# A change to a kernel

A Trainium2 kernel in raw Bass. Each change is traced through the code before it is run; then its result is given, and at the end why.

## The inputs

From the reference program:

~~~python
D_MODEL = 1024
BATCH = 1
SEQ = 256
DEPTH = 2
N_META = 16
EPS = 1e-6
GATE_CLAMP = 1.0 - 1e-6
CONV_DIM = D_MODEL // 2
CONV_K = 31
MLA_HEADS = D_MODEL // 128
Q_RANK = D_MODEL // 4
KV_RANK = D_MODEL // 8
NOPE_DIM = 64
ROPE_DIM = 32
V_DIM = 64
QK_DIM = NOPE_DIM + ROPE_DIM
ROPE_BASE = 10000.0
Q_BLOCK = 128
HGRN_HEADS = D_MODEL // 256
HGRN_DK = 128
HGRN_DV = (D_MODEL // 2) // HGRN_HEADS
HGRN_CHUNK = 64
D_FF = 4 * D_MODEL
N_BRANCH = 3
SPLIT_SIZES = (
    2 * CONV_DIM,
    Q_RANK,
    KV_RANK,
    ROPE_DIM,
    HGRN_HEADS * HGRN_DK,
    HGRN_HEADS * HGRN_DK,
    HGRN_HEADS * HGRN_DV,
    HGRN_HEADS * HGRN_DV,
    N_BRANCH * D_MODEL,
)
SPLIT_POINTS = tuple(int(s) for s in np.cumsum(SPLIT_SIZES)[:-1])
N_IN = int(sum(SPLIT_SIZES))
DEEPNORM_ALPHA = (2.0 * DEPTH) ** 0.25
DEEPNORM_BETA = (8.0 * DEPTH) ** -0.25
LN_EPS = 1e-5
N_ATTN_HEADS = 8
REL_BUCKETS = 32
REL_MAX_DIST = 2048
A_HEADS = 8
A_HEAD_DIM = D_MODEL // 16
A_BLOCK = 128
def setup_inputs(seed=0):
    out = dict(first_inputs(seed))
    for name, value in second_inputs(seed + 1).items():
        if name != "x":
            out[name + "_2"] = value
    return out
def setup_inputs(seed=0):
    import zlib
    import numpy as np
    out = dict(_drawn_inputs(seed))
    spreads = {}
    factors = {'conv_ln_b': 4.386,
     'q_a_norm_g': 3.512,
     'q_norm_g': 3.492,
     'k_norm_g': 3.84,
     'rel_bias_2': 4.632,
     'ab_conv_2': 2.825,
     'ab_head_norm_2': 34.105,
     'c_gate_b_2': 8.0,
     'c_cmp_pos_2': 4.663,
     'moe_br_g_2': 7.07,
     'moe_br_e_2': 26.068}
    for name, (base, spread) in spreads.items():
        noise = np.random.default_rng([zlib.crc32(name.encode()), seed]).standard_normal(out[name].shape)
        drawn = base * np.exp(spread * noise) if base else spread * noise
        out[name] = jnp.asarray(drawn.astype(out[name].dtype))
    for name, factor in factors.items():
        out[name] = (out[name] * factor).astype(out[name].dtype)
    return out
~~~

## The kernel

This version passes the check below. Parts that the changes do not touch are left out, as marked.

~~~python
from contextlib import ExitStack
import numpy as np
import concourse.bass as bass
from concourse import mybir
F32 = mybir.dt.float32
F32R = mybir.dt.float32r
I32 = mybir.dt.int32
ALU = mybir.AluOpType
ACT = mybir.ActivationFunctionType
AX = mybir.AxisListType
D = 1024
KT = D // 128
# ... lines 13 to 15 left out
T = SEQ + N_META
TOK1 = [(0, 128), (128, 128), (256, T - 256)]
TP = 288
# ... lines 19 to 21 left out
HEADS = 8
NOPE, ROPE, QK, VD = 64, 32, 96, 64
# ... lines 24 to 28 left out
ALPHA = (2.0 * DEPTH) ** 0.25
# ... lines 30 to 36 left out
NEG = -1e30
# ... lines 38 to 45 left out
def feature_chunks(w):
    k, m = w.shape
    return w.reshape(k // 128, 128, m // 128, 128).transpose(2, 1, 0, 3).reshape(m // 128, 128, k)
# ... lines 49 to 53 left out
def padded(a):
    out = np.zeros((a.shape[0], 128, CHUNK), np.float32)
    out[:, :, : a.shape[2]] = a
    return out
def weight_stream(i):
    out = []
    for l in range(DEPTH):
        w = i["w_in"][l]
        at = np.cumsum([0, 1024, 256, 128, 32, 512, 512, 512, 512, 3072])
        conv, cq, ckv, rope, hq, hf, hi, hg, gate = (w[:, at[j] : at[j + 1]] for j in range(9))
# ... lines 64 to 78 left out
        f1, f2 = feature_chunks(i["w_ff1"][l]), feature_chunks(i["w_ff2"][l]).reshape(KT, 128, 4, 1024)
        for half in range(2):
            out += [f1[FH * half : FH * half + FH], f2[:, :, 2 * half : 2 * half + 2].transpose(0, 2, 1, 3).reshape(-1, 128, 1024)]
    w = i["ab_w_in_2"][0]
    part = lambda j: w[:, 512 * j : 512 * j + 512]
    out += [feature_chunks(part(0)), feature_chunks(part(1)), token_chunks(part(2))]
    out += [feature_chunks(part(3)), feature_chunks(part(4)), token_chunks(part(5)), feature_chunks(part(6))]
    out += [feature_chunks(i["ab_w_out_2"][0])]
    moe = lambda l: experts(i["moe_w_gate_2"][l], i["moe_w_up_2"][l], i["moe_w_down_2"][l])
    out += [moe(0)]
    w = i["c_w_in_2"][0]
    kv = w[:, D : D + 1536].reshape(D, 3, 2, 256)
# ... lines 91 to 100 stand in the diff
    for e in range(NEXP):
        out += [token_chunks(gate[e]), token_chunks(up[e]), down[e].reshape(4, 128, 1024)]
    return np.concatenate(out, axis=0)
def layout(widths):
    at, out = 0, {}
# ... lines 106 to 122 left out
        at, n = PARAMS[name]
# ... lines 124 to 149 left out
        at = PARAMS[f"rbias{l}"][0]
# ... lines 151 to 164 left out
        at, n = CONSTS[name]
# ... lines 166 to 185 left out
    put("eps", np.tile([EPS, LN_EPS], (128, 1)))
# ... lines 187 to 191 left out
    def __call__(self, ins, sem=None):
        sem = sem or self.step
# ... lines 194 to 200 left out
        self.slot, self.turn, self.before, self.last = [], [], [], {}
# ... lines 202 to 208 left out
        before = self.last.get(slot)
# ... lines 210 to 221 left out
        self.splits, self.split, self.next, self.paused = splits, split, 0, False
# ... lines 223 to 234 left out
        self.psum, self.full, self.free = psum, full, free
        self.next, self.uses, self.of = 0, [0] * 8, {}
    def take(self, pe, key, bank=None):
        if bank is None:
            bank, self.next = self.next, (self.next + 1) % 8
        n = self.uses[bank]
        self.uses[bank] = n + 1
        assert key not in self.of, key
        self.of[key] = (bank, n)
        if n:
            pe.wait_ge(self.free[bank], n)
        return self.psum[:, bank, :]
# ... lines 247 to 256 left out
    def await_read(self, eng, key):
        b, n = self.of[key]
        eng.wait_ge(self.free[b], n + 1)
def build_program(nc, stream, params, consts, x_in, out, scratch):
    n_chunks = stream.shape[0] // 128
    with ExitStack() as ctx:
        def sb(name, *shape, dtype=F32, stack=ctx):
            return stack.enter_context(nc.sbuf_tensor(name, [128, *shape], dtype))
        sems = {}
        def sem(name):
            if name not in sems:
                sems[name] = ctx.enter_context(nc.semaphore(name))
            return sems[name]
# ... lines 270 to 276 left out
        RS = sb("RS", TP)
        MU = sb("MU", TP)
        psum = ctx.enter_context(nc.psum_tensor("psum", [128, 8, 512], F32))
        SM = sb("SM", 264)
# ... lines 281 to 284 left out
        with ExitStack() as phase:
            MIX = sb("MIX", KT, T, stack=phase)
            GATE1 = sb("GATE1", KT, T, stack=phase)
            HN = sb("HN", KT, T, stack=phase)
            GATES = [sb("GATE0", KT, T, stack=phase), GATE1]
            BIAS_C = sb("BIAS_C", HEADS, 256, stack=phase)
            BIAS_A = sb("BIAS_A", HEADS, 256, stack=phase)
            region = sb("region", size, stack=phase)
        with ExitStack() as parts:
# ... lines 294 to 306 left out
            with ExitStack() as phase:
# ... lines 308 to 310 left out
                XG_HI, XG_LO = (sb(f"XG_{p}", KT, 384, dtype=F32R, stack=phase) for p in ("HI", "LO"))
# ... lines 312 to 326 left out
        def at_region(*shape):
            n = int(np.prod(shape))
            v = region[:, used[0] : used[0] + n]
            used[0] += n
            assert used[0] <= region.shape[1], (used[0], region.shape)
            if len(shape) == 2:
                return v.rearrange("p (a b) -> p a b", a=shape[0])
            if len(shape) == 3:
                return v.rearrange("p (a b c) -> p a b c", a=shape[0], b=shape[1])
            return v
# ... lines 337 to 355 left out
        KH = at_region(HEADS, T)
# ... lines 357 to 362 left out
        AQ = at_region(KT, 256)
        AK = at_region(KT, 256)
        AV = at_region(2, 512)
        BV = at_region(2, 512)
        BIN = at_region(8, 259)
        BC = at_region(8, 256)
        SBO = at_region(4, 256)
        YAB = at_region(KT, 256)
        ROWS = SQ[:, :2048].rearrange("p (r t) -> p r t", r=8)
        COLS = at_region(16)
        P = [GATES[1][:, :, :].rearrange("p k t -> p (k t)")[:, 512 * j : 512 * j + 512].rearrange("p (i t) -> p i t", i=2) for j in range(4)]
        P += [MIX[:, :, :].rearrange("p k t -> p (k t)")[:, 512 * j : 512 * j + 512].rearrange("p (i t) -> p i t", i=2) for j in range(2)]
        PT = [at_region(384) for _ in range(4)]
# ... lines 376 to 383 stand in the diff
        BLK = [b.rearrange("p (i n) -> p i n", i=32) for b in (at_region(960), MIX[:, :, :].rearrange("p k t -> p (k t)")[:, :960])]
        CHID = BC
        def par(name, rows=128):
            at, n = PARAMS[name]
            return PAR[:rows, at : at + n]
        def cst(name, lo=0, n=None, rows=128):
            at, w = CONSTS[name]
            return CST[:rows, at + lo : at + lo + (w if n is None else n)]
        def ones(k, m):
            return cst("ones", 0, m, k)
        ident = lambda k: cst("ident", 0, k, k)
        HT = XT[:, :, N_META:T]
        LOGITS = SQ[:20, 2048:2304]
        banks = Banks(psum, [sem(f"bank_full{b}") for b in range(8)], [sem(f"bank_free{b}") for b in range(8)])
        arrived = [sem(f"weights_arrived{s}") for s in range(ROUTED_RING)]
        w_used, split_hi, split_lo, split_used = (sem(n) for n in ("weights_used", "split_hi", "split_lo", "split_used"))
# ... lines 400 to 406 left out
        def _(pe):
# ... lines 408 to 411 left out
            def mm(dst, w, x, start=True, stop=True, done=None):
                if isinstance(w, tuple):
                    mm(dst, w[0], x[0], start, False)
                    mm(dst, w[0], x[1], False, False)
                    mm(dst, w[1], x[0], False, stop, done)
                    return
                ins = nc.tensor.matmul(dst, w, x, start=start, stop=stop, skip_group_check=True)
                if done is not None:
                    ins.then_inc(done, 1)
                    filled(done)
                elif state["release"]:
                    ins.then_inc(state["release"].pop(0), 1)
            def turn(dst, src, k, done=None):
                ins = nc.tensor.transpose(dst, src, ident(k))
                if done is not None:
                    ins.then_inc(done, 1)
                    filled(done)
            def columns(w, lo, n):
                return tuple(p[:, lo : lo + n] for p in w) if isinstance(w, tuple) else w[:, lo : lo + n]
            def chunk(split=False, routed=None):
                n = state["n"]
                splits.place(routed)
                state["n"] += 1
                state["release"] += [state["held"]] if state["held"] is not None else []
                state["held"] = split_used if split else w_used
                if split:
                    i = len(splits.chunks)
                    splits.chunks.append(n)
                    pe.wait_ge(split_lo, i + 1)
                    return W_HI[:, i % SPLIT, :], W_LO[:, i % SPLIT, :]
                pe.wait_ge(arrived[splits.slot[n]], 16 * splits.turn[n])
                return ring_slot(n)
            def take(*key, bank=None):
                dst = banks.take(pe, key, bank)
                keys[banks.filled(key).name] = key
                return dst, banks.filled(key)
# ... lines 448 to 681 left out
            def a_scores(h):
# ... lines 683 to 685 left out
                rows = slice(64 * (h % 2), 64 * (h % 2) + 64)
# ... lines 687 to 689 left out
            def turn_probs(key, ready, count, p):
                pe.wait_ge(sem(ready), count)
                dst, done = take(*key)
                for i, s, b in ((0, 0, 0), (1, 0, 128), (1, 1, 256)):
                    turn(dst[:, b : b + 128], p[:, i, 128 * s : 128 * s + 128], 128, done if s else None)
# ... lines 695 to 752 left out
            def router_rows(l):
                pe.wait_ge(sem("router_scaled"), l + 1)
                dst, done = take("router_rows", l, bank=2)
                for k in range(KT):
                    if k == KT - 1:
                        mm(dst[:20, :256], par(f"router{l}")[:, 20 * k : 20 * k + 20], ht(k), False, True, done)
                    else:
                        w = par(f"router{l}")[:, 20 * k : 20 * k + 20]
                        ins = nc.tensor.matmul(dst[:20, :256], w, ht(k), start=k == 0, stop=False, skip_group_check=True)
                        ins.then_inc(sem("router_read"), 1)
                pe.wait_ge(sem("before"), l + 1)
# ... lines 764 to 787 left out
            def again(*key):
                return banks.tile(key), banks.filled(key)
# ... lines 790 to 833 left out
            def total(l, q):
                return banks.tile(("moe", l, "total", q)), banks.filled(("moe", l, "total", q))
            def wide_down(l, e, c):
# ... lines 837 to 841 left out
                hi, lo = hidden_parts[e]
# ... lines 843 to 845 left out
            def rows(l, part, e, c):
# ... lines 847 to 854 left out
            def rows_turn(l, e):
                banks.await_read(pe, ("moe", l, "up", e))
# ... lines 857 to 859 left out
            def rows_down(l, e, c):
# ... lines 861 to 863 left out
                if c == 0:
                    banks.await_read(pe, ("moe", l, "turned", e))
# ... lines 866 to 868 left out
            def scatter(l, s):
                for m in range(KT):
                    if m % 4 == 0:
                        banks.await_read(pe, ("moe", l, "rows", s, m // 4))
# ... lines 873 to 891 left out
            def c_in():
# ... lines 893 to 897 left out
                    project(("c_k", j), x_parts, 256)
                tokens(("c_v",), x_tok, TOK2)
                at = PARAMS["wcg"][0]
                for i in range(2):
                    dst, done = take("c_gate", i)
# ... lines 903 to 936 stand in the diff
                    for key in (("c_q", 7), ("c_k", 3)):
                        banks.await_read(pe, key)
                for i in range(2):
# ... lines 940 to 964 stand in the diff
                for b in range(2):
                    banks.await_read(pe, ("c_turned", h, b))
# ... lines 967 to 974 stand in the diff
                    steps[name](*args)
                splits.marks["step", name, *args] = (len(splits.chunks), state["n"])
            splits.known = frozenset(splits.chunks)
            assert state["n"] == n_chunks, (state["n"], n_chunks)
        def bc(ap, shape):
            return ap.to_broadcast(shape)
        SCALE_MLA = QK ** -0.5
        QUERY_SCALE, QUERY_MINUS = (RT[:, 24 * j : 24 * j + 24].rearrange("p (i h) -> p i h", i=3) for j in range(2))
# ... lines 983 to 985 left out
        def _(act):
            lane = Lane(act, sem("scalar_step"))
            def split(s, n):
                act.wait_ge(arrived[splits.slot[n]], 16 * splits.turn[n])
# ... lines 990 to 992 left out
            follow = Follower(splits, split)
            def fn(dst, src, f, sem_=None, **kw):
                lane(nc.scalar.activation(dst, src, f, **kw), sem_)
            def fn_free(dst, src, f, key, **kw):
                nc.scalar.activation(dst, src, f, **kw).then_inc(banks.freed(key), 1)
                banks.await_read(act, key)
                follow(key)
            def wait_bank(*key):
                return banks.await_(act, key)
            def evacuate(key, dst, n=T, f=ACT.Copy, rows=128, **kw):
                fn_free(dst, wait_bank(*key)[:rows, :n], f, key, **kw)
# ... lines 1004 to 1007 left out
            def start():
                act.wait_ge(sem("lower_bound_args"), 1)
                fn(ST[:, 8:16], ST[:, 8:16], ACT.Exp, sem("lower_bound_exps"))
# ... lines 1011 to 1014 left out
            def store_bias():
                banks.await_read(act, ("bucket_bias",))
                act.dma_start(scratch, MIX[:HEADS, 0:2, :].rearrange("p a b -> p (a b)")[:, :384]).then_inc(sem("bias_stored"), 16)
                act.wait_ge(sem("bias_stored"), 16)
            def norm(r):
                if r == 0:
                    act.wait_ge(sem("x_loaded"), 16)
                for k in range(KT):
# ... lines 1023 to 1026 left out
                    fn(SQ[:, T * k : T * k + T], XT[:, k, :], ACT.Square, sem("norm_squares"))
# ... lines 1028 to 1046 left out
            def mla_in(l):
                for j in range(2):
                    src = wait_bank("cq", l, j)
                    fn(SQ[:, T * (4 + j) : T * (5 + j)], src[:, :T], ACT.Square, sem("latent_squares") if j else None)
# ... lines 1051 to 1223 left out
            def x_high(tiles):
                for k in tiles:
                    fn(X_HI[:, k, :], HT[:, k, :], ACT.Copy, sem("x_hi"))
            def x_tok_high(l, i):
                for h in range(2):
                    fn(XK_HI[:, i, 512 * h : 512 * h + 512], wait_bank("x_tok", l, i, h), ACT.Copy, sem("x_tok_hi"))
            def abreast(l, *step):
                follow.to(min(splits.marks["step", step[0], l, *step[1:]][0] + SPLIT - 1, splits.first["moe", l, "last"] + 1))
            def moe_lead(l):
# ... lines 1233 to 1239 left out
                for i in range(2):
                    act.wait_ge(sem("group_max"), l + 1)
                    s = RT[:, 56 + 4 * i : 60 + 4 * i]
                    fn(s, RT[:, 20 * i : 20 * i + 4], ACT.Exp, sem("group_exps"), bias=RT[:, 42 + i : 43 + i], accum_out=RT[:, 44 + i : 45 + i])
                act.wait_ge(sem("top_gap"), l + 1)
                fn(RT[:, 46:48], RT[:, 46:48], ACT.Exp, sem("top_exps"))
# ... lines 1246 to 1270 left out
            def rows(l, part, e, c):
# ... lines 1272 to 1274 left out
            def rows_turn(l, e):
                abreast(l, "rows_turn", e)
                fn(HS_HI[:, :, :], wait_bank("moe", l, "turned", e)[:, :].rearrange("p (c n) -> p c n", c=4), ACT.Copy, sem("rows_hi"))
            def rows_down(l, e, c):
                if (e % GROUP, c) == (GROUP - 1, 3):
                    abreast(l, "rows_down", e, c)
                    s = e // GROUP - 1
                    for h in range(2):
                        src = wait_bank("moe", l, "rows", s, h)[:, :].rearrange("p (c n) -> p c n", c=4)
                        fn(slot_rows(XG_HI, s)[:, 4 * h : 4 * h + 4, :], src, ACT.Copy, sem("rows_out_hi"))
            def moe_done(l):
                follow.to(splits.first["moe", l, "last"] + 1)
                follow.ceilings.pop(0)
            def c_in():
                for j in range(4):
                    evacuate(("c_src", j), BIN[:, j, :256], 256)
                for j in range(8):
                    evacuate(("c_q", j), AQ[:, j, :], 256, scale=C_SCALE)
                for j in range(4):
                    evacuate(("c_k", j), AK[:, j, :], 256)
                follow(("c_v", "chunks"))
                for i in range(2):
# ... lines 1297 to 1348 stand in the diff
        @block.vector
        def _(dve):
            lane = Lane(dve, sem("vector_step"))
            def split(s, n):
                dve.wait_ge(split_hi, s + 1)
                lane(nc.vector.tensor_tensor(W_LO[:, s % SPLIT, :], ring_slot(n), W_HI[:, s % SPLIT, :].bitcast(F32), ALU.subtract), split_lo)
            follow = Follower(splits, split)
            def tt(dst, a, b, op, done=None):
                lane(nc.vector.tensor_tensor(dst, a, b, op), done)
            def ts(dst, a, s1, s2, op0, op1=None, done=None):
                ins = nc.vector.tensor_scalar(dst, a, s1, s2, op0) if op1 is None else nc.vector.tensor_scalar(dst, a, s1, s2, op0, op1)
                lane(ins, done)
# ... lines 1361 to 1364 left out
            def wait_bank(*key):
                return banks.await_(dve, key)
            def free(ins, *key):
                ins.then_inc(banks.freed(key), 1)
                banks.await_read(dve, key)
                follow(key)
# ... lines 1371 to 1383 left out
            def start():
# ... lines 1385 to 1392 left out
                tt(ST[:, 12:16], l1, ST[:, 16:20], ALU.subtract, sem("lower_bound_args"))
# ... lines 1394 to 1415 left out
            def norm(r):
# ... lines 1417 to 1421 left out
                for k in range(KT):
                    stt(HN[:, k, :], XT[:, k, :], g[:, k : k + 1], RS[:, :T], ALU.mult, ALU.mult, sem("normed"))
# ... lines 1424 to 1542 left out
            def key_spread(l, lo):
                if lo == 0:
                    dve.wait_ge(sem("keys_turned"), l + 1)
                for h in range(lo, lo + 4):
                    src = wait_bank("head_root", l, h)
                    ins = nc.vector.scalar_tensor_tensor(KH[:QK, h, :], KH[:QK, h, :], par(f"kn{l}", QK), src[:QK, :T], ALU.mult, ALU.mult)
                    free(ins, "head_root", l, h)
            def query_roots(l):
                src = wait_bank("query_roots", l)
                for i, (_, n) in enumerate(TOK1):
                    at = slice(HEADS * i, HEADS * i + HEADS)
                    ts(QUERY_SCALE[:n, i, :], src[:n, at], SCALE_MLA, None, ALU.mult)
                    ins = nc.vector.tensor_scalar(QUERY_MINUS[:n, i, :], src[:n, at], -SCALE_MLA, None, ALU.mult)
# ... lines 1556 to 1559 left out
            def att_scores(l, h):
                s = 16 * (h % 3)
                for i, (lo, n) in enumerate(TOK1):
# ... lines 1563 to 1565 left out
                    ins = nc.vector.tensor_tensor_reduce(P2[h % 3][:n, i, : lo + n], src[:n, : lo + n], cst("causal", 256 - lo, lo + n)[:n, :],
# ... lines 1567 to 1626 left out
            def a_scores(h):
                s = 32 + 16 * (h % 2)
                for i in range(2):
# ... lines 1630 to 1632 left out
                    ins = nc.vector.tensor_tensor_reduce(P[h % 2][:, i, : 128 * i + 128], src[:, : 128 * i + 128], BIAS_A[:, h, 128 - 128 * i :],
# ... lines 1634 to 1691 left out
            def c_split(h):
# ... lines 1693 to 1699 left out
            def layer_norm(r):
# ... lines 1701 to 1713 left out
                ins = nc.vector.tensor_tensor(LOGITS[:, :], src[:20, :256], RS[:20, :256], ALU.mult)
# ... lines 1715 to 1804 left out
            def wide_hidden(l, e, q):
                at = slice(2 * q, 2 * q + 2)
                hi, lo = hidden_parts[e]
                src = wait_bank("moe", l, "up", e, q)[:, :].rearrange("p (j n) -> p j n", j=2)
                banks.await_read(dve, ("moe", l, "gate", e, q))
                free(nc.vector.tensor_tensor(HE[:, at, :], src, SGM[:, at, :], ALU.mult), "moe", l, "up", e, q)
                tt(HE[:, at, :], HE[:, at, :], bc(GB[:, e : e + 1, :], [128, 2, 256]), ALU.mult)
                split_tile(hi[:, at, :], lo[:, at, :], HE[:, at, :], sem("hidden"))
            def rows(l, part, e, c):
                if (part, c) == ("up", 3):
                    abreast(l, "rows", part, e, c)
                    src = wait_bank("moe", l, "up", e)
                    banks.await_read(dve, ("moe", l, "gate", e))
                    g = e - GROUP
                    free(nc.vector.scalar_tensor_tensor(HS[:, :], src[:, :], SLOTG[:, g : g + 1], SGB[:, :], ALU.mult, ALU.mult), "moe", l, "up", e)
            def rows_turn(l, e):
                abreast(l, "rows_turn", e)
                dve.wait_ge(sem("rows_hi"), (NEXP - GROUP) * l + e - GROUP + 1)
                src = wait_bank("moe", l, "turned", e)[:, :].rearrange("p (c n) -> p c n", c=4)
                free(nc.vector.tensor_tensor(HS_LO[:, :, :], src, HS_HI[:, :, :].bitcast(F32), ALU.subtract), "moe", l, "turned", e)
            def rows_down(l, e, c):
                if (e % GROUP, c) == (GROUP - 1, 3):
                    abreast(l, "rows_down", e, c)
                    s = e // GROUP - 1
                    for h in range(2):
                        dve.wait_ge(sem("rows_out_hi"), 6 * l + 2 * s + h + 1)
                        src = wait_bank("moe", l, "rows", s, h)[:, :].rearrange("p (c n) -> p c n", c=4)
                        hi, lo = (slot_rows(tile, s)[:, 4 * h : 4 * h + 4, :] for tile in (XG_HI, XG_LO))
                        free(nc.vector.tensor_tensor(lo, src, hi.bitcast(F32), ALU.subtract), "moe", l, "rows", s, h)
            def split_x(r, tiles=range(KT)):
# ... lines 1835 to 1838 left out
            def split_y(k):
                split_tile(X_HI[:, k, :], X_LO[:, k, :], YAB[:, k, :], sem("x_split"))
# ... lines 1841 to 1869 left out
            def moe_done(l):
                follow.to(splits.first["moe", l, "last"] + 1)
                for q in range(4):
                    src = wait_bank("moe", l, "total", q)[:, :].rearrange("p (k n) -> p k n", k=2)
                    x = HT[:, 2 * q : 2 * q + 2, :]
                    ins = nc.vector.scalar_tensor_tensor(x, x, ALPHA, src, ALU.mult, ALU.add)
                    free(ins, "moe", l, "total", q)
                follow.ceilings.pop(0)
            def blocks(s):
                for g in range(2):
                    banks.await_read(dve, ("c_src", 2 * s + g))
                pos = par("pos")
                for g in range(2):
                    x = BIN[:, 2 * s + g, :256].rearrange("p (c r) -> p r c", r=16)
                    for a in range(2):
                        pv = pos[:, 32 * s + 16 * a : 32 * s + 16 * a + 16, None]
# ... lines 1886 to 1903 stand in the diff
                    for b in range(2):
                        c = s + 2 * (b + 1) + i
                        ins = nc.vector.tensor_tensor_reduce(P[2 * (h % 3) + b][:, i, :n], src[:, n * b : n * b + n], BIAS_C[:, h, 256 - n :],
                                                             1.0, NEG, ALU.add, ALU.max, SM[:, c : c + 1])
                        if b:
# ... lines 1909 to 1960 stand in the diff
        @block.gpsimd
        def _(pool):
            lane = Lane(pool, sem("gpsimd_step"))
            def start():
                for l in range(DEPTH):
# ... lines 1966 to 1979 left out
            def hgrn_args(l, i):
# ... lines 1981 to 1988 left out
                lane(nc.gpsimd.tensor_tensor(qq, bc(b[:, None, :, :], shape), bc(ref, shape), ALU.subtract), None if i else sem("decay_args"))
                if i:
                    kk = d[:, 1024 : 1024 + 4 * lo].rearrange("p (h s) -> p h s", h=4)
                    lane(nc.gpsimd.tensor_tensor(kk, bc(HB[:, :, lo : lo + 1], [128, 4, lo]), HB[:, :, :lo], ALU.subtract), sem("decay_args"))
# ... lines 1993 to 1997 left out
            def ab_in():
                banks.await_(pool, ("aq", 0))
                lane(nc.gpsimd.memset(BIN[:, :, 0:3], 0.0), sem("b_padding"))
# ... lines 2001 to 2005 left out
        def _(sp):
# ... lines 2007 to 2057 left out
def schedule():
# ... lines 2059 to 2086 left out
    s += [("split_x", -1), ("ab_in",), ("a_scores", 0)]
# ... lines 2088 to 2092 left out
    s += [("b_taps", HEADS - 1), ("if_in",), ("b_conv",), ("b_gates",), ("bv_in",), ("gate_rows",), ("b_scores", 0), ("bo_in", 0)]
    for h in range(H4 - 1):
        s += [("b_norm_weights", h), ("b_scores", h + 1), ("bo_in", h + 1), ("b_turn", h)]
        s += [("bo_gates",)] if h == H4 - 2 else []
        s += [("b_values", h)]
    s += [("b_norm_weights", H4 - 1), ("b_mean", 0), ("b_turn", H4 - 1), ("y_chunks",), ("b_var", 0), ("b_root", 0), ("split_a",), ("b_recip", 0)]
# ... lines 2099 to 2111 stand in the diff
        s += [("layer_norm", 2 * l + 1)]
    return s
def kernel(**inputs):
    from concourse import bacc, mybir as _mybir
    from concourse.bass_utils import run_bass_kernel_spmd
    i = {k: np.asarray(v) for k, v in inputs.items()}
    tokens = np.concatenate([i["meta"], i["x"][0]], axis=0)
    arrays = {
        "weights": np.ascontiguousarray(weight_stream(i).reshape(-1, CHUNK)),
        "params": parameters(i),
        "consts": constants(),
        "x": np.ascontiguousarray(tokens.T.reshape(KT, 128, T).transpose(1, 0, 2)),
# ... lines 2124 to 2132 left out
~~~

## The check

Each version is built for the chip and then run in the instruction-level simulator with its race detector on. The run must end, and the outputs must be finite and agree with the reference within bounds. A version can fail by a data race, a semaphore race, a deadlock, NaN or inf, wrong values, a read of memory that it has not written, or a refusal by the build. The simulator fills memory that was never written with NaN and refuses most reads of bytes that still belong to an earlier tile. The race detector takes semaphore waits and drains, with what follows from them, as order. Queue order serves between TensorE's matmuls and transposes, except in the row-tile case below; on another engine it does not order a compute instruction's write after an earlier compute instruction's read, whatever the distance. It also counts as data races, when nothing orders them, two engines on one PSUM bank and 32-partition quadrant, reads included; two matmuls from different row tiles of one tiling mode into one bank and quadrant; and two Pool instructions in which different Q7 cores both read or both write the same 16 partitions, the cores being counted from each operand's start partition. A wait on an engine's compute instruction covers its earlier compute instructions. Most reads of SBUF or PSUM bytes last written under another tensor's name are refused, padding included.

## Change 1, to the kernel above

~~~diff
--- before.py
+++ after.py
@@ -91,10 +91,9 @@
     out += [feature_chunks(kv[:, 0].reshape(D, 512)), feature_chunks(w[:, :D])]
     out += [feature_chunks(kv[:, 1, 0]), feature_chunks(kv[:, 2, 0])]
     out += [token_chunks(kv[:, 1:, 1].reshape(D, 512))]
-    for s in range(2):
-        out += [i["c_cmp_w1_2"][0, s].reshape(8, 4, 128, 256).transpose(0, 2, 1, 3).reshape(8, 128, 1024)]
-    w2 = i["c_cmp_w2_2"][0].reshape(2, 2, 128, 128).transpose(2, 0, 1, 3).reshape(1, 128, 512)
-    out += [padded(w2), feature_chunks(i["c_w_out_2"][0]), moe(1)]
+    w1 = [i["c_cmp_w1_2"][0, s].reshape(8, 4, 128, 256).transpose(0, 2, 1, 3).reshape(8, 128, 1024) for s in range(2)]
+    w2 = padded(i["c_cmp_w2_2"][0].reshape(2, 2, 128, 128).transpose(2, 0, 1, 3).reshape(1, 128, 512))
+    out += [w1[0], w1[1][:2], w2, w1[1][2:], w2, feature_chunks(i["c_w_out_2"][0]), moe(1)]
     return np.concatenate(out, axis=0)
 def experts(gate, up, down):
     out = []
@@ -376,8 +375,9 @@
         PAIRS = [GATES[1][:, :, :].rearrange("p k t -> p (k t)")[:, 1024 * j : 1024 * j + 1024] for j in range(2)]
         PAIRS += [MIX[:, :, :].rearrange("p k t -> p (k t)")[:, :1024]]
         PAIRS = [p.rearrange("p (b i t) -> p b i t", b=2, i=2) for p in PAIRS]
-        PC = [SM[:, 130 + 32 * j : 162 + 32 * j].rearrange("p (i t) -> p i t", i=2) for j in range(3)]
-        PCT = [at_region(256) for _ in range(2)]
+        PC = YAB[:, 0, :].rearrange("p (i h n) -> p i h n", i=2, h=HEADS)
+        PCS = YAB[:, 1, :48].rearrange("p (a i h) -> p a i h", a=3, i=2)
+        PCT = BIN[:, :, :].rearrange("p a b -> p (a b)")[:, : HEADS * 256].rearrange("p (h t) -> p h t", h=HEADS)
         KC = at_region(30)
         VC = at_region(2, 128)
         CG = at_region(2, 24)
@@ -903,34 +903,32 @@
                     mm(dst[:, :24], ones(1, 128), par("cgbias", 1), True, False)
                     for k in range(KT):
                         mm(dst[:, :24], ht_tok(k, 128 * i, 128), PAR[:, at + 24 * k : at + 24 * k + 24], False, k == 7, done if k == 7 else None)
-            def compress(s):
-                pe.wait_ge(sem("blocks"), s + 1)
-                dst, done = take("c_hidden", s)
-                for c in range(8):
-                    w = chunk()
-                    for j in range(4):
-                        n = 4 * c + j
-                        mm(dst[:30, :256], BLK[s][:, n, :], w[:, 256 * j : 256 * j + 256], n == 0, n == 31, done if n == 31 else None)
-            def compress2():
+            def compress(s, c):
+                if c == 0:
+                    pe.wait_ge(sem("blocks"), s + 1)
+                    take("c_hidden", s)
+                dst, done = again("c_hidden", s)
                 w = chunk()
-                for s in range(2):
-                    pe.wait_ge(sem("c_gelu"), s + 1)
-                    dst, done = take("c_hidden_turned", s)
+                for j in range(4):
+                    n = 4 * c + j
+                    mm(dst[:30, :256], BLK[s][:, n, :], w[:, 256 * j : 256 * j + 256], n == 0, n == 31, done if n == 31 else None)
+            def c_hidden(s):
+                pe.wait_ge(sem("c_gelu"), s + 1)
+                dst, done = take("c_hidden_turned", s)
+                for j in range(2):
+                    turn(dst[:, 32 * j : 32 * j + 30], CHID[:30, 2 * s, 128 * j : 128 * j + 128], 30, done if j else None)
+            def c_blocks(s):
+                w = chunk()
+                banks.await_read(pe, ("c_hidden_turned", s))
+                hid = CHID[:, 2 * s + 1, :]
+                for g in range(1 + s):
+                    dst, done = take("c_cmp", s, g)
                     for j in range(2):
-                        turn(dst[:, 32 * j : 32 * j + 30], CHID[:30, 2 * s, 128 * j : 128 * j + 128], 30, done if j else None)
-                    banks.await_read(pe, ("c_hidden_turned", s))
-                    hid = CHID[:, 2 * s + 1, :]
-                    for g in range(1 + s):
-                        dst, done = take("c_cmp", s, g)
-                        for j in range(2):
-                            wt = w[:, 256 * s + 128 * j : 256 * s + 128 * j + 128]
-                            if s == 0:
-                                mm(dst[:, :30], wt, hid[:, 32 * j : 32 * j + 30], j == 0, j == 1, done if j else None)
-                            else:
-                                mm(dst[:15, :128], hid[:, 32 * j + 15 * g : 32 * j + 15 * g + 15], wt, j == 0, j == 1, done if j else None)
-            def c_products(h):
-                c_windows(h)
-                c_compressed(h)
+                        wt = w[:, 256 * s + 128 * j : 256 * s + 128 * j + 128]
+                        if s == 0:
+                            mm(dst[:, :30], wt, hid[:, 32 * j : 32 * j + 30], j == 0, j == 1, done if j else None)
+                        else:
+                            mm(dst[:15, :128], hid[:, 32 * j + 15 * g : 32 * j + 15 * g + 15], wt, j == 0, j == 1, done if j else None)
             def c_windows(h):
                 g = h // 4
                 if h == 0:
@@ -940,25 +938,26 @@
                     n = 128 * i + 128
                     dst, done = take("c", h, i)
                     mm(dst[:, : 2 * n].rearrange("p (b t) -> p b t", b=2), AQ[:, h, 128 * i : 128 * i + 128], AK[:, g : g + 3 : 2, :n], done=done)
-            def c_compressed(h):
-                g = h // 4
-                if h == 0:
-                    for key in (("c_cmp", 0, 0), ("c_cmp", 1, 1)):
-                        banks.await_read(pe, key)
-                dst, done = take("c_c", h)
-                for i in range(2):
-                    mm(dst[:, 16 * i : 16 * i + 15], AQ[:, h, 128 * i : 128 * i + 128], KC[:, 15 * g : 15 * g + 15], done=done if i else None)
-            def c_turn(h):
-                c_turn_windows(h)
-                c_turn_compressed(h)
+            def c_products(h):
+                c_windows(h)
+            def c_compressed():
+                banks.await_read(pe, ("c_cmp", 0, 0))
+                dst, done = take("c_compressed")
+                for i in range(2):
+                    for h in range(HEADS):
+                        at, g = 128 * i + 16 * h, h // 4
+                        mm(dst[:, at : at + 15], AQ[:, h, 128 * i : 128 * i + 128], KC[:, 15 * g : 15 * g + 15], done=done if (i, h) == (1, HEADS - 1) else None)
+            def c_compressed_turn():
+                pe.wait_ge(sem("compressed_probs"), 1)
+                for p in range(4):
+                    dst, done = take("compressed_turned", p)
+                    for h in (2 * p, 2 * p + 1):
+                        for i in range(2):
+                            at = 256 * (h % 2) + 128 * i
+                            turn(dst[:15, at : at + 128], PC[:, i, h, :15], 128, done if (h % 2, i) == (1, 1) else None)
             def c_turn_windows(h):
                 for b in range(2):
-                    turn_probs(("c_turned", h, b), "c_probs", (1 if h < 2 else 2) * h + 1, P[2 * (h % 3) + b])
-            def c_turn_compressed(h):
-                pe.wait_ge(sem("c_probs"), 3 + h if h < 2 else 2 * h + 2)
-                dst, done = take("c_turned", h, 2)
-                for i in range(2):
-                    turn(dst[:15, 128 * i : 128 * i + 128], PC[h % 3][:, i, :15], 128, done if i else None)
+                    turn_probs(("c_turned", h, b), "c_probs", h + 1, P[2 * (h % 3) + b])
             def c_values(h):
                 g = h // 4
                 dst, done = take("c_pv", h)
@@ -967,8 +966,10 @@
                     v = 256 * b + 128 * g
                     mm(dst[:, 0:256], AV[:, 0, v : v + 128], PT[2 * (h % 2) + b][:, 0:256], b == 0, False)
                     mm(dst[:, 128:256], AV[:, 1, v : v + 128], PT[2 * (h % 2) + b][:, 256:384], False, False)
-                banks.await_read(pe, ("c_turned", h, 2))
-                mm(dst[:, 0:256], VC[:15, g, :], PCT[h % 2][:15, :], False, True, done)
+                banks.await_read(pe, ("compressed_turned", h // 2))
+                if h == 0:
+                    banks.await_read(pe, ("c_cmp", 1, 1))
+                mm(dst[:, 0:256], VC[:15, g, :], PCT[:15, h, :], False, True, done)
             steps = locals()
             for name, *args in SCHEDULE:
                 if name in steps:
@@ -1297,52 +1298,50 @@
                     evacuate(("c_v", i), AV[:, i, :], 512)
                 for i in range(2):
                     evacuate(("c_gate", i), CG[:, i, :], 24, ACT.Sigmoid)
-            def compress(s):
-                if s:
-                    fn(RS[:1, T : T + 1], cst("eps", 0, 1, 1), ACT.Gelu_apprx_tanh)
+            def c_gelu(s):
+                fn(RS[:1, T : T + 1], cst("eps", 0, 1, 1), ACT.Gelu_apprx_tanh)
                 src = wait_bank("c_hidden", s)
                 fn(CHID[:30, 2 * s, :], src[:30, :256], ACT.Gelu_apprx_tanh, sem("c_gelu"))
-                if s:
-                    fn(RS[:1, T : T + 1], cst("eps", 0, 1, 1), ACT.Exp)
-            def compress2():
-                for s in range(2):
-                    src = wait_bank("c_hidden_turned", s)[:, :64].rearrange("p (j n) -> p j n", j=2)[:, :, :30]
-                    fn_free(CHID[:, 2 * s + 1, :64].rearrange("p (j n) -> p j n", j=2)[:, :, :30], src, ACT.Copy, ("c_hidden_turned", s))
-                    for g in range(1 + s):
-                        if s == 0:
-                            evacuate(("c_cmp", s, g), KC[:, :], 30)
-                        else:
-                            evacuate(("c_cmp", s, g), VC[:15, g, :], 128, rows=15)
+                fn(RS[:1, T : T + 1], cst("eps", 0, 1, 1), ACT.Exp)
+            def c_hidden(s):
+                src = wait_bank("c_hidden_turned", s)[:, :64].rearrange("p (j n) -> p j n", j=2)[:, :, :30]
+                fn_free(CHID[:, 2 * s + 1, :64].rearrange("p (j n) -> p j n", j=2)[:, :, :30], src, ACT.Copy, ("c_hidden_turned", s))
+            def c_blocks(s):
+                for g in range(1 + s):
+                    if s == 0:
+                        evacuate(("c_cmp", s, g), KC[:, :], 30)
+                    else:
+                        evacuate(("c_cmp", s, g), VC[:15, g, :], 128, rows=15)
+            def c_compressed():
+                act.wait_ge(sem("compressed_centered"), 1)
+                p = PC[:, :, :, :15]
+                fn(p, p, ACT.Exp, sem("compressed_exps"))
+            def c_compressed_turn():
+                act.wait_ge(sem("blocks"), 2)
+                for p in range(4):
+                    evacuate(("compressed_turned", p), PCT[:15, 2 * p : 2 * p + 2, :].rearrange("p h t -> p (h t)"), 512, rows=15)
             def c_scores(h):
-                for part, pieces in enumerate((((0, 1), (0, 2)), ((1, 1), (1, 2)), ((0, 0), (1, 0)))):
-                    c_exps(h, 6 + 3 * (h - 3) + part + 1, pieces)
+                for part in range(2):
+                    c_exps(h, 4 + 2 * (h - 4) + part + 1, ((part, 1), (part, 2)))
             def c_windows(h):
-                if h < 2:
-                    c_exps(h, h + 1, ((0, 1), (0, 2), (1, 1), (1, 2)))
-            def c_compressed(h):
-                c_exps(h, h + 4, (() if h < 2 else ((0, 1), (0, 2), (1, 1), (1, 2))) + ((0, 0), (1, 0)))
+                c_exps(h, h + 1, ((0, 1), (0, 2), (1, 1), (1, 2)))
             def c_exps(h, maxima, pieces):
                 act.wait_ge(sem("c_max"), maxima)
                 s = 64 + 20 * (h % 3)
                 for i, b in pieces:
-                    p = PC[h % 3][:, i, : 7 + 8 * i] if b == 0 else P[2 * (h % 3) + b - 1][:, i, : 128 * i + 128]
+                    p = P[2 * (h % 3) + b - 1][:, i, : 128 * i + 128]
                     c = 2 * b + i
                     fn(p, p, ACT.Exp, sem("c_exps"), bias=SM[:, s + 6 + c : s + 7 + c], accum_out=SM[:, s + 12 + c : s + 13 + c])
-            def c_turn(h):
-                c_turn_windows(h)
-                c_turn_compressed(h)
             def c_turn_windows(h):
                 before = ("c_pv", h - 2) if h >= 2 else None
                 for b in range(2):
                     turned(("c_turned", h, b), PT[2 * (h % 2) + b], before)
-            def c_turn_compressed(h):
-                evacuate(("c_turned", h, 2), PCT[h % 2][:15, :], 256, rows=15)
             def c_values(h):
                 fn(X_HI[:, h, :], wait_bank("c_pv", h)[:, :256], ACT.Copy, sem("c_high"))
                 follow(("c_pv", h))
             steps = locals()
             for name, *args in SCHEDULE:
-                follow.paused = name in ("blocks", "compress", "compress2", "c_windows", "c_compressed", "c_norm_windows", "c_turn_windows")
+                follow.paused = name in ("blocks", "compress", "c_gelu", "c_hidden", "c_blocks", "c_windows", "c_compressed", "c_compressed_norm", "c_compressed_turn")
                 if name in steps:
                     steps[name](*args)
                 follow(("step", name, *args))
@@ -1886,18 +1885,16 @@
                         tt(BLK[s][:, 16 * a : 16 * a + 16, 15 * g : 15 * g + 15], x[:, :, a : a + 15], bc(pv, [128, 16, 15]), ALU.add,
                            sem("blocks") if (g, a) == (1, 1) else None)
                 if s == 0:
-                    for a in PC:
-                        lane(nc.vector.memset(a, 0.0))
-            def compress(s):
+                    lane(nc.vector.memset(PC[:, 0, :, 7:15], NEG))
+            def c_gelu(s):
                 dve.wait_ge(sem("c_gelu"), s + 1)
                 free(nc.vector.memset(SM[:, 31:32], 0.0), "c_hidden", s)
             def c_scores(h):
                 c_windows(h)
-                c_compressed(h)
             def c_windows(h):
                 s = 64 + 20 * (h % 3)
                 if h >= 3:
-                    wait_bank("c_turned", h - 3, 2)
+                    wait_bank("c_turned", h - 3, 1)
                 for i in range(2):
                     n = 128 * i + 128
                     src = wait_bank("c", h, i)
@@ -1909,52 +1906,53 @@
                             free(ins, "c", h, i)
                         else:
                             lane(ins)
-                    if h >= 3:
+                    if h >= 4:
                         c_negated(h, slice(2 + i, 6, 2))
-                if h < 3:
+                if h < 4:
                     c_negated(h, slice(2, 6))
-            def c_compressed(h):
-                s = 64 + 20 * (h % 3)
-                src = wait_bank("c_c", h)
+            def c_compressed():
+                src = wait_bank("c_compressed")[:, :256].rearrange("p (i h n) -> p i h n", i=2, h=HEADS)
                 for i in range(2):
                     n = 7 + 8 * i
-                    bias_ = BIAS_C[:, h, 128 * (1 - i) + 31 :: 16]
-                    ins = nc.vector.tensor_tensor_reduce(PC[h % 3][:, i, :n], src[:, 16 * i : 16 * i + n], bias_, 1.0, NEG, ALU.add, ALU.max, SM[:, s + i : s + i + 1])
+                    at = 128 * (1 - i) + 31
+                    ins = nc.vector.tensor_tensor(PC[:, i, :, :n], src[:, i, :, :n], BIAS_C[:, :, at : at + 16 * n - 15 : 16], ALU.add)
                     if i:
-                        free(ins, "c_c", h)
+                        free(ins, "c_compressed")
                     else:
                         lane(ins)
-                c_negated(h, slice(0, 2))
+                p, top = PC[:, :, :, :15], PCS[:, 0, :, :]
+                lane(nc.vector.tensor_reduce(top, p, AX.X, ALU.max))
+                ts(top, top, NEG / 10, None, ALU.max)
+                tt(p, p, bc(top[:, :, :, None], [128, 2, HEADS, 15]), ALU.subtract, sem("compressed_centered"))
+            def c_compressed_norm():
+                dve.wait_ge(sem("compressed_exps"), 1)
+                banks.await_read(dve, ("c_gate", 1))
+                p, total, f = PC[:, :, :, :15], PCS[:, 1, :, :], PCS[:, 2, :, :]
+                lane(nc.vector.tensor_reduce(total, p, AX.X, ALU.add))
+                ts(total, total, 1e-30, None, ALU.max)
+                lane(nc.vector.reciprocal(f, total))
+                tt(f, f, CG[:, :, :HEADS], ALU.mult)
+                tt(p, p, bc(f[:, :, :, None], [128, 2, HEADS, 15]), ALU.mult, sem("compressed_probs"))
             def c_negated(h, which):
                 s = 64 + 20 * (h % 3)
                 ts(SM[:, s + 6 : s + 12][:, which], SM[:, s : s + 6][:, which], NEG / 10, -1.0, ALU.max, ALU.mult, sem("c_max"))
-            def c_norm(h):
-                c_scale(h, 6 * h + 6, (1, 2, 0))
             def c_norm_windows(h):
-                c_scale(h, 4 * h + 4, (1, 2))
-            def c_norm_compressed(h):
-                c_scale(h, 10 + 2 * h, (0,))
-            def c_scale(h, exps, branches):
                 s = 64 + 20 * (h % 3)
-                lo, hi = 2 * min(branches), 2 * max(branches) + 2
-                dve.wait_ge(sem("c_exps"), exps)
+                dve.wait_ge(sem("c_exps"), 4 * h + 4)
                 banks.await_read(dve, ("c_gate", 1))
-                ts(SM[:, s + 12 + lo : s + 12 + hi], SM[:, s + 12 + lo : s + 12 + hi], 1e-30, None, ALU.max)
-                lane(nc.vector.reciprocal(SM[:, s + lo : s + hi], SM[:, s + 12 + lo : s + 12 + hi]))
-                f = SM[:, s + lo : s + hi].rearrange("p (b i) -> p b i", i=2)
-                g = CG[:, :, :].rearrange("p i (b h) -> p b i h", b=3)[:, lo // 2 : hi // 2, :, h]
-                tt(f, f, g, ALU.mult)
-                if 1 in branches:
-                    for i in range(2):
-                        n = 128 * i + 128
-                        p = PAIRS[h % 3][:, :, i, :n]
-                        tt(p, p, bc(SM[:, s + 2 + i : s + 6 : 2][:, :, None], [128, 2, n]), ALU.mult, sem("c_probs") if i else None)
-                if 0 in branches:
-                    p = PC[h % 3][:, :, :15]
-                    tt(p, p, bc(SM[:, s : s + 2, None], [128, 2, 15]), ALU.mult, sem("c_probs"))
+                f = SM[:, s + 2 : s + 6]
+                ts(SM[:, s + 14 : s + 18], SM[:, s + 14 : s + 18], 1e-30, None, ALU.max)
+                lane(nc.vector.reciprocal(f, SM[:, s + 14 : s + 18]))
+                f2 = f.rearrange("p (b i) -> p b i", i=2)
+                g = CG[:, :, :].rearrange("p i (b h) -> p b i h", b=3)[:, 1:3, :, h]
+                tt(f2, f2, g, ALU.mult)
+                for i in range(2):
+                    n = 128 * i + 128
+                    p = PAIRS[h % 3][:, :, i, :n]
+                    tt(p, p, bc(SM[:, s + 2 + i : s + 6 : 2][:, :, None], [128, 2, n]), ALU.mult, sem("c_probs") if i else None)
             steps = locals()
             for name, *args in SCHEDULE:
-                follow.paused = name in ("blocks", "compress", "compress2", "c_windows", "c_compressed", "c_norm_windows", "c_turn_windows")
+                follow.paused = name in ("blocks", "compress", "c_gelu", "c_hidden", "c_blocks", "c_windows", "c_compressed", "c_compressed_norm", "c_compressed_turn")
                 if name in steps:
                     steps[name](*args)
                 follow(("step", name, *args))
@@ -2099,13 +2097,16 @@
     s += [("b_values", H4 - 1), ("b_mean", 1), ("b_scale", 0), ("b_var", 1), ("b_root", 1), ("b_recip", 1), ("b_scale", 1)]
     for l in range(2):
         if l:
-            s += [("split_x", 1), ("c_in",), ("blocks", 0), ("blocks", 1), ("compress", 0), ("c_windows", 0), ("c_windows", 1)]
-            s += [("c_norm_windows", 0), ("c_norm_windows", 1), ("compress", 1), ("c_windows", 2), ("c_turn_windows", 0), ("c_turn_windows", 1), ("compress2",)]
-            s += [("c_compressed", h) for h in range(3)]
+            press = lambda s_, *at: [("compress", s_, c) for c in at]
+            s += [("split_x", 1), ("c_in",), ("blocks", 0), ("blocks", 1), ("c_windows", 0), ("c_windows", 1)] + press(0, 0, 1, 2)
+            s += [("c_norm_windows", 0), ("c_norm_windows", 1)] + press(0, 3) + [("c_windows", 2)] + press(0, 4, 5, 6, 7) + [("c_norm_windows", 2), ("c_gelu", 0)]
+            s += press(1, 0) + [("c_hidden", 0)] + press(1, 1) + [("c_blocks", 0)] + press(1, 2) + [("c_compressed",)] + press(1, 3)
+            s += [("c_turn_windows", 0)] + press(1, 4) + [("c_turn_windows", 1)] + press(1, 5, 6) + [("c_compressed_norm",)] + press(1, 7)
+            s += [("c_gelu", 1), ("c_windows", 3), ("c_hidden", 1), ("c_compressed_turn",), ("c_blocks", 1)]
             for h in range(HEADS):
-                later = [h + 2] if 1 <= h < HEADS - 2 else []
-                s += [("c_norm_compressed" if h < 2 else "c_norm", h)] + [("c_products", j) for j in later]
-                s += [("c_turn_compressed" if h < 2 else "c_turn", h)] + ([("c_split", h - 1)] if h else [])
+                later = [h + 2] if 2 <= h < HEADS - 2 else []
+                s += ([("c_norm_windows", h)] if h >= 3 else []) + [("c_products", j) for j in later]
+                s += ([("c_turn_windows", h)] if h >= 2 else []) + ([("c_split", h - 1)] if h else [])
                 s += [("c_scores", j) for j in later] + [("c_values", h)]
             s += [("c_split", HEADS - 1)]
         s += [("y_out", l), ("layer_norm", 2 * l), ("router", l), ("order", l)] + experts_order(l)
~~~

### Trace

**Step 1. Hunks in order.**
- Weight stream: the second block's `w1` is split 2 + 6, with `w2` sent twice.
- Buffers: `PC` moves to `YAB` row 0, `PCS` is new on row 1, and `PCT` moves onto `BIN`.
- PE: `compress(s, c)` goes chunk by chunk. `c_hidden`, `c_blocks`, one `c_compressed` bank for all heads, and `c_compressed_turn` are new.
- PE: `c_turn_windows` waits `c_probs` at `h + 1`, and `c_values` reads `PCT[:15, h, :]`.
- ACT: `c_gelu`, `c_hidden`, `c_blocks` and `c_compressed_turn` are new, and `c_compressed` now covers all heads, with new `c_max` counts and a new paused list.
- DVE: the memset now writes `NEG` into `PC`. `c_compressed` and `c_compressed_norm` cover all heads, `c_scale` is folded into `c_norm_windows`, and the `c_turned` index goes from 2 to 1.
- Schedule: compression is interleaved with windows 0 to 3.

**Step 2. Does the chunk order match?**
The stream gives 8 chunks of `w1[0]`, 2 of `w1[1]`, `w2`, 6 of `w1[1]`, `w2`. The schedule takes `compress(0,0..7)`, `compress(1,0)`, `compress(1,1)`, `c_blocks 0`, `compress(1,2..7)`, `c_blocks 1`. They agree. Each chunk's first matmul has no `done`, so it pops the pending release. Closed.

**Step 3. Are `PC`, `PCS` and `PCT` fully written before they are read?**
`YAB[:,0,:]` has 256 = 2·8·16 elements, and `PCS` takes 3·2·8 = 48. For i=0 the add writes columns 0..6 and the memset 7..14. For i=1 the add writes 0..14. Column 15 is never read.

The bias slice at i=0 is 159:256:16, which gives 7 elements. At i=1 it is 31:256:16, which gives 15.

`BIN` has 8·259 = 2072 elements and `PCT` needs 2048. ACT fills it under `act.wait_ge(sem("blocks"), 2)`, after the last `blocks` read of `BIN`. Four evacuations of 512 fill rows :15. Closed.

**Step 4. Numbers of the compressed softmax.**
A masked entry near -1e30 minus a top clamped at -1e29 is still hugely negative, so its exp is 0. The total is clamped at 1e-30, and 0 times 1e30 times the gate is 0. Branch 0 of `CG` is `[:, :, :HEADS]`, as `"p i (b h)"` lays it out. No NaN arises here. The broadcast operands have three free dimensions. Earlier uses of `tensor_reduce` are in lines left out.

**Step 5. Semaphore counts.**
`c_negated` adds 1 for h = 0..3, and `c_exps(h, h + 1, ...)` agrees. For h = 4 the two parts wait for 5 and 6. For h = 7 they wait for 11 and 12. `c_exps` gains 4 per head, so head 3's wait is 16. `c_probs` gains 1 per head, matching `h + 1`. Closed.

**Step 6. Bank rotation: can a take block on an open `c_hidden`?**
Call the bank of `("c_hidden", 0)` b. The takes that follow are:
- `c 2`: b+1, b+2
- `c_hidden 1`: b+3
- `c_hidden_turned 0`: b+4
- `c_cmp 0`: b+5
- `c_compressed`: b+6
- `c_turned 0`: b+7, b
- `c_turned 1`: b+1, b+2

The take on b needs `c_gelu(0)`, which stands earlier on ACT and DVE. `c_windows 3` then takes b+3 and needs `c_gelu(1)`, whose inputs end at `compress(1,7)`, already issued. `c_compressed_turn` takes b+6, b+7, b and b+1. `c_blocks 1` takes b+2 and b+3, the latter freed by DVE in `c_windows 3`. No cycle shows.

Each accumulation group has its bank to itself, so no other `first_mm` clears its bits. The sixteen single-shot starts in `c_compressed` clear only bits, which the Trainium skill's PSUM page says leaves the data standing.

**Step 7. Is the moved `c_windows 2` safe for its storage?**
Head 2 uses `P[2 * (h % 3) + b]`, that is `P[4]` and `P[5]`. These come from `P += [MIX[:, :, :]...[:, 512 * j : 512 * j + 512]`, covering `MIX` columns 0..511 and 512..1023.

`BLK` is built from `(at_region(960), MIX[:, :, :].rearrange("p k t -> p (k t)")[:, :960])`, so `BLK[1]` is `MIX` columns 0..959. The two overlap on 960 columns.

`BLK[1]` is written by `blocks(1)` and read by `mm(dst[:30, :256], BLK[s][:, n, :], ...)` for s=1.

In the old schedule `("compress", 1)` stood before `("c_windows", 2)`. PE finished every read of `BLK[1]` before filling `("c", 2, i)`, so DVE's `wait_bank("c", h, i)` covered those reads.

The new order is `press(0, 3) + [("c_windows", 2)] + press(0, 4, 5, 6, 7)`, with `press(1, 0)` only afterwards. All eight `compress(1, c)` steps now follow.

**Step 8. Does some wait order the write and the read anyway?**
The DVE write is the `tensor_tensor_reduce` into `P[4][:, 0, :128]` and `P[5][:, 0, :128]`, then rows i=1. Its only PE wait is the full semaphore of `("c", 2, i)`. That comes before `compress(0,4)`, so it covers no read by `compress(1, c)`. The guard `if h >= 3` does not apply to head 2.

On PE, `compress(1, 0)` waits `blocks` at 2, met before `c_windows 0`. It then waits on the free count of bank b+3, whose previous holder eight takes back is `("c_gate", 1)`, freed by ACT in `c_in`. Last, it waits for weight arrival, tied to PE's own releases. None of these waits names DVE's `c_windows 2`, or ACT's in-place `Exp` on `P[4]`.

PE first meets such an order in `c_hidden(0)`, through `c_gelu`, after `compress(1, 0)`. The reads of `BLK[1][:, 0..3, :]`, columns 0..119, are therefore unordered with the DVE writes of `P[4]` columns 0..127 and the ACT and norm writes after them.

`compress(1, 1..7)` comes after `c_gelu`, so it surely reads scores and probabilities where blocks should be. That would also make the values of the second stream wrong.

**Step 9. Remaining places, briefly.**
`wait_bank("c_turned", h - 3, 1)` covers both transposes of head h-3 on PE. `VC` is covered by the `h == 0` read wait, and `KC` by `("c_cmp", 0, 0)`. The Follower body, with the effect of unpausing `c_turn_windows`, is left out. It is not needed for the verdict.

**Step 10. Weighing.**
The overlap of `P[4]`/`P[5]` with `BLK[1]` is fixed by printed lines, and the unordered pair exists on every schedule. The race detector should report it in the second compression's first chunk, before any output is compared. The wrong values stand behind it. The forecast is a data race on `MIX` between DVE (and ACT) in head 2's windows and PE's `compress(1, 0)`.

Verdict before the run: it fails with a data race (chance of passing: 4 in 100).

### Result

The version failed with a data race.

~~~text
RaceCondition: Single-core race (core 0)
READ(MIX) without proper synchronization with prior op WRITE(MIX) which is Activation instruction #1001, but this READ is only synchronized with Activation instructions through #992.
Prior Instruction I-17098 : ACT Activation wait:S[c_max]>=3 out=[dt.float32@MIX_set:[[2176, 128], [1, 128]], dt.float32@SM_set+118:[[264, 128], [1, 1]]] in=[dt.float32@MIX_set:[[2176, 128], [1, 128]], dt.float32@SM_set+112:[[264, 128], [1, 1]], 1, 0] func=ActivationFunctionType.Exp  update:S[c_exps]++1
Current Instruction I-10582 :  PE Matmult wait:S[weights_arrived2]>=1888 out=[dt.float32@psum_set+2560:[[4096, 30], [1, 256]]] in=[dt.float32@ring_set+2048:[[4096, 128], [1, 256]], dt.float32@MIX_set:[[2176, 128], [1, 30]]] start_tensor_calc=True stop_tensor_calc=False tile_size=(128, 32) tile_position=(0, 0)  update:S[weights_used]++1
~~~

## Trying a fix

Steps 7 and 8 found it: ACT #1001 is head 2's first exponential, waiting `c_max` at 3 and writing `P[4]`; the PE read is `compress(1, 0)`, synchronized only through ACT #992. `MIX` has 2176 columns, so `BLK[1]` fits behind the pairs' 1024, keeping the new schedule.

~~~diff
--- before.py
+++ after.py
@@ -382,5 +382,5 @@
         VC = at_region(2, 128)
         CG = at_region(2, 24)
-        BLK = [b.rearrange("p (i n) -> p i n", i=32) for b in (at_region(960), MIX[:, :, :].rearrange("p k t -> p (k t)")[:, :960])]
+        BLK = [b.rearrange("p (i n) -> p i n", i=32) for b in (at_region(960), MIX[:, :, :].rearrange("p k t -> p (k t)")[:, 1024:1984])]
         CHID = BC
         def par(name, rows=128):
~~~

`BLK[1]` takes columns 1024 to 1983 of `MIX`, while `P[4]`, `P[5]` and `PAIRS[2]` end at 1023, so head 2 no longer touches the blocks. No count, region total or schedule entry changes, and `blocks(1)` writes all 960 elements. Left-out users of the tail of `MIX` and a second fault later in the new softmax or the Follower remain possible; the printed counts and bank turns hold. Chance of passing: 80 in 100.

The patched version passed the check.

The pass confirms that the shared columns of `MIX` were the fault, and that no left-out use of its tail trips the check; the patched version was not run on a chip. The patch cures the fault by giving blocks and pairs separate bytes. It adds no wait and gives up no part of the change, only 960 columns of the tail. The printed lines show no second place to mend.

## Why change 1 failed

The rule is the check's: waits and drains, with what follows from them, order one engine against another; the place of a step in the shared schedule does not.

Before the change, all of `("compress", 1)` stood ahead of `("c_windows", 2)`, so the full semaphore of head 2's score bank covered PE's reads of `BLK[1]`.

A chip would be harmed (not run): the Trainium skill's overview page says that engines synchronize only through semaphores, and `compress(1, 1)` to `(1, 7)` follow the `c_gelu` wait, so they read overwritten blocks.

The trace in hindsight. Step 7 decided it, by setting `P[4]`/`P[5]` against `BLK[1]` in `MIX` and comparing the two schedules; Step 8 then found `c_gelu` one chunk too late to order the first read. The wrong values in Steps 8 and 10 follow from the same overlap: the 120 columns of each later chunk include rewritten ones. The run stopped at the race and compared no values. The pass of the patched version settles, for the simulator, the points left open on `tensor_reduce` (Step 4), bank rotation (Step 6) and the left-out Follower body (Step 9).

To carry over. When a schedule change moves a step earlier, list every buffer it writes, including aliases carved from one tensor by flat column ranges, and check that the accesses through the other alias that must come first are still covered by the waits ahead of the write, directly or by what follows from them.
